# A change to a kernel

A Trainium2 kernel in raw Bass. Each change is traced through the code before it is run; then its result is given, and at the end why.

## The inputs

From the reference program:

~~~python
D_MODEL = 1024
BATCH = 1
SEQ = 128
DEPTH = 1
DEC_BATCH = 1
DEC_SEQ = 512
PAST_LEN = 128
GRID_W = 64
HEAD_DIM = 64
N_HEADS = 12
N_KV_HEADS = 4
GQA_GROUP = N_HEADS // N_KV_HEADS
ATTN_DIM = N_HEADS * HEAD_DIM
KV_DIM = N_KV_HEADS * HEAD_DIM
F_GROUPS = 4
F_HD = 64
F_DIM = F_GROUPS * F_HD
MIX_DIM = F_DIM + ATTN_DIM
IN_DIM = F_DIM + ATTN_DIM + 2 * KV_DIM
WINDOW = 128
Q_BLOCK = 128
ROPE_THETA = 10000.0
N_EXPERTS = 64
TOP_K = 8
N_EXPERT_GROUPS = 8
TOPK_GROUPS = 4
EXPERT_DIM = 256
SHARED_DIM = 256
ROUTED_SCALE = 2.5
MOE_BLOCK = 128
EPS = 1e-6
kernel_name = 'hybrid_fourier_swa_moe_diffusion_step'
_drawn_inputs = setup_inputs
def setup_inputs(seed: int = 0) -> dict:
    key = jax.random.key(seed)
    ks = jax.random.split(key, 24)
    f32 = jnp.float32
    def nrm(k, shape, scale):
        return jax.random.normal(k, shape, f32) * scale
    D = D_MODEL
    return {
        'x_prompt': nrm(ks[0], (BATCH, SEQ, D), 1.0),
        'x_sample': nrm(ks[1], (DEC_BATCH, DEC_SEQ, D), 1.0),
        'cache_k': nrm(ks[2], (DEC_BATCH, DEPTH, PAST_LEN, N_KV_HEADS, HEAD_DIM), 1.0),
        'cache_v': nrm(ks[3], (DEC_BATCH, DEPTH, PAST_LEN, N_KV_HEADS, HEAD_DIM), 1.0),
        'c': nrm(ks[4], (DEC_BATCH, D), 1.0),
        'c_ctx': nrm(ks[5], (D,), 1.0),
        'w_mod': nrm(ks[6], (DEPTH, D, 6 * D), 0.5 * D ** -0.5),
        'b_mod': nrm(ks[7], (DEPTH, 6 * D), 0.02),
        'norm1': 1.0 + nrm(ks[8], (DEPTH, D), 0.05),
        'w_in': nrm(ks[9], (DEPTH, D, IN_DIM), D ** -0.5),
        'w_fourier': nrm(ks[10], (DEPTH, F_GROUPS, F_HD, F_HD), F_HD ** -0.5),
        'sink': nrm(ks[11], (DEPTH, N_HEADS), 0.5),
        'w_out': nrm(ks[12], (DEPTH, MIX_DIM, D), MIX_DIM ** -0.5),
        'norm2': 1.0 + nrm(ks[13], (DEPTH, D), 0.05),
        'w_router': nrm(ks[14], (DEPTH, D, N_EXPERTS), D ** -0.5),
        'router_bias': nrm(ks[15], (DEPTH, N_EXPERTS), 0.01),
        'w_gate': nrm(ks[16], (DEPTH, N_EXPERTS, D, EXPERT_DIM), D ** -0.5),
        'w_up': nrm(ks[17], (DEPTH, N_EXPERTS, D, EXPERT_DIM), D ** -0.5),
        'w_down': nrm(ks[18], (DEPTH, N_EXPERTS, EXPERT_DIM, D), EXPERT_DIM ** -0.5),
        'ws_gate': nrm(ks[19], (DEPTH, D, SHARED_DIM), D ** -0.5),
        'ws_up': nrm(ks[20], (DEPTH, D, SHARED_DIM), D ** -0.5),
        'ws_down': nrm(ks[21], (DEPTH, SHARED_DIM, D), SHARED_DIM ** -0.5),
        'norm_f': 1.0 + nrm(ks[22], (D,), 0.05),
    }
def setup_inputs(seed=0):
    import zlib
    import numpy as np
    out = dict(_drawn_inputs(seed))
    spreads = {}
    factors = {'sink': 8.0}
    for name, (base, spread) in spreads.items():
        noise = np.random.default_rng([zlib.crc32(name.encode()), seed]).standard_normal(out[name].shape)
        drawn = base * np.exp(spread * noise) if base else spread * noise
        out[name] = __import__('jax').numpy.asarray(drawn.astype(out[name].dtype))
    for name, factor in factors.items():
        out[name] = (out[name] * factor).astype(out[name].dtype)
    return out
~~~

## The kernel

This version passes the check below. Parts that the changes do not touch are left out, as marked.

~~~python
from contextlib import ExitStack
import numpy as np
import concourse.bass as bass
from concourse import mybir
F32 = mybir.dt.float32
BF16 = mybir.dt.bfloat16
I32 = mybir.dt.int32
U32 = mybir.dt.uint32
ALU = mybir.AluOpType
ACT = mybir.ActivationFunctionType
AX = mybir.AxisListType.X
P = 128
D = 1024
KD = D // P
LAT = 4
T = 1 + LAT
NTOK = T * P
# ... lines 18 to 22 left out
E = 64
TOPK = 8
# ... lines 25 to 29 left out
R = 32
# ... lines 31 to 48 left out
NQ = len(TILES) // 4
LAST = tuple((FIRST[n] + UNITS[r] - 1) // 4 for n, r in enumerate(ORDER))
XGROUPS = 14
XBLK = 4 * XGROUPS
NT = NQ + XBLK
SLOTS = 5
RBUF = 2 * SLOTS
NROW = NTOK * TOPK
SLOT = 6144
# ... lines 58 to 87 left out
    for half, where in ((0, pos // 64), (1, pos % 64)):
# ... lines 89 to 114 left out
def build(nc, x_prompt, x_sample, cache_k, cache_v, c, c_ctx, w_mod, b_mod, norm1, w_in, w_fourier, sink,
# ... lines 116 to 118 left out
    with ctx:
        def sb(name, shape, dt=F32):
            return ctx.enter_context(nc.sbuf_tensor(name, shape, dt))
        def sem(name):
            return ctx.enter_context(nc.semaphore(name))
        h2_dram = nc.dram_tensor("h2_rows", (NTOK, ROW), F32, kind="Internal").ap()
        y_dram = nc.dram_tensor("expert_rows", (NROW, D), F32, kind="Internal").ap()
        mod_dram = nc.dram_tensor("mod_rows", (6, 2, D), F32, kind="Internal").ap()
        ring = sb("ring", [P, 4 * SLOT])
        xs = sb("xs", [P, T, D])
        reg_h = sb("reg_h", [P, 5120])
        reg_p = sb("reg_p", [P, 7680])
        reg_b = sb("reg_b", [P, 6144])
        reg_y = sb("reg_y", [P, 2560])
        def view(reg, off, *dims):
            n = int(np.prod(dims))
            v = reg[:, off:off + n]
            if len(dims) == 2:
                v = v.rearrange("p (a b) -> p a b", a=dims[0])
            if len(dims) == 3:
                v = v.rearrange("p (a b c) -> p a b c", a=dims[0], b=dims[1])
            return v
        def slot(s):
            return s * SLOT
# ... lines 143 to 168 left out
        folded = view(ring, slot(2) + 2048, 4, FD)
        pairs = view(ring, slot(2) + 3072, 2, FD)
        m_cs = view(reg_b, 4864, 2, 2, P)
        g1bc = view(ring, slot(0) + 4096, 2, D)
        a2bc = view(ring, slot(1) + 4096, 2, D)
        sh2bc = view(reg_b, 2048, 2, D)
        n2bc = view(reg_b, 4096, D)
        g2bc = view(reg_b, 0, 2, D)
        nfbc = view(reg_b, 2048, D)
# ... lines 178 to 180 left out
        a_oh = [halves(reg_h, 2176 + 512 * i, TOPK * P).rearrange("p (k q) -> p k q", k=TOPK) for i in range(2)]
        x2_tmp = view(reg_p, 5632, D)
        sg_up = [view(reg_b, 5120 + F * (t % 4), F) for t in range(T)]
        up = view(reg_b, 3072, 2, F)
        sh_tmp = view(reg_y, 1024, D)
        h2row = view(reg_y, 0, 2, D)
        b_oh = [halves(reg, off, 2 * TOPK * NT).rearrange("p (k v b) -> p k v b", k=TOPK, v=2)
                for reg, off in ((reg_h, 4224), (reg_y, 0))]
        hits = [halves(reg, off, TOPK * NT).rearrange("p (k b) -> p k b", k=TOPK) for reg, off in ((reg_h, 3200), (reg_y, 1024))]
        row_p = view(reg_h, 3712, NT)
        tile_i = view(reg_h, 3840, NT).bitcast(U32)
        xg = view(reg_h, 0, 2, ROW)
        xg_t = view(reg_h, 2176, 2, KD * P)
        hh = view(reg_h, 4224, 2, F)
        sg = view(reg_p, 6144, 2, F)
        gm = view(reg_p, 6656, T, E)
# ... lines 197 to 202 stand in the diff
        onesb = sb("onesb", [P, P], BF16)
        upper = sb("upper", [P, P], BF16)
        marks = sb("marks", [P, P], BF16)
        tiles = sb("tiles", [E, 4 * NQ])
        cv = sb("cv", [P, 2, KD])
        cw = sb("cw", [P, 2, KD])
        silu_w = view(reg_b, 5888, KD, R)
# ... lines 210 to 214 left out
        mod_rows = [view(reg_p, 6656, 512), view(reg_p, 7168, 512), view(reg_b, 5376, 512)]
        pieces = [view(ring, slot(2), 2048), view(ring, slot(2) + 2048, 2048), view(ring, slot(2) + 4096, 2048),
                  view(ring, s3 + 2048, 2048), view(ring, s3 + 4096, 2048), view(reg_b, 0, 2048), view(reg_b, 2048, 2048),
# ... lines 218 to 242 left out
        ecol = view(reg_b, 3904, NT)
# ... lines 244 to 262 left out
        row_i = sb("row_i", [P, NT], U32)
        tok_i = sb("tok_i", [P, NT], U32)
        tokc = sb("tokc", [P, 2], U32)
        rowc = sb("rowc", [P, 2], U32)
        bank = [ctx.enter_context(nc.psum_tensor(f"bank{i}", [P, 512], F32)) for i in range(8)]
# ... lines 268 to 349 left out
        s_gu = [sem(f"gate_up_slot{i}_then_rows_in") for i in range(SLOTS)]
        s_dn = [sem(f"down_slot{i}_then_rows_in") for i in range(SLOTS)]
# ... lines 352 to 356 left out
        s_tab = sem("tables_ready")
# ... lines 358 to 361 left out
        s_sht = sem("shared_h_transposed")
# ... lines 363 to 365 left out
        s_shx = sem("shared_added")
        s_xg = [sem(f"gathered{i}") for i in range(2)]
        s_idx = sem("pool_index_copied")
# ... lines 369 to 372 left out
        s_g = sem("block_gate_up_done")
# ... lines 374 to 377 left out
        s_y = sem("block_down_done")
        s_ya = sem("block_y_by_act")
        s_yb = sem("block_y_by_dve")
        s_yo = [sem(f"scattered{i}") for i in range(2)]
# ... lines 382 to 387 stand in the diff
        s_x3 = sem("x3_ready")
        s_fin = sem("outputs_ready")
        s_out = sem("outputs_out")
        s_nf = sem("final_norm_in")
# ... lines 392 to 402 left out
        homes = (view(ring, slot(3), SLOT), view(ring, slot(0), SLOT), view(ring, slot(1), SLOT), view(reg_p, 0, SLOT),
                 view(ring, slot(2), SLOT))
        def gate_up_in(n):
            return s_gu[n % SLOTS], 32 * (n // SLOTS + 1)
        def down_in(n):
            return s_dn[n % SLOTS], 16 * (n // SLOTS + 1)
        def at_least(eng, s, value):
            if not isinstance(value, int) or value > 0:
                eng.wait_ge(s, value)
        def w_gu(home):
            return home[:, 0:4096].rearrange("p (w k f) -> p k w f", w=2, k=KD)
        def w_dn(home):
# ... lines 415 to 426 stand in the diff
                return s_fr, t + 1
# ... lines 428 to 433 stand in the diff
        wu_v = w_up.rearrange("l e (p k) f -> (l e) p (k f)", p=P)
        wd_v = w_down.rearrange("l e (p k) n -> (l e) p (k n)", p=P)
        wmod_v = w_mod[0].rearrange("(p k) n -> p k n", p=P)
        win_v = w_in[0].rearrange("(k p) n -> p k n", p=P)
        wout_f = w_out[0, 0:FD].rearrange("(k p) n -> p k n", p=P)
        wout_a = w_out[0, FD:D].rearrange("(a b g d) n -> b d a g n", a=2, b=2, g=3)
        @block.sync
        def _(sp):
# ... lines 442 to 445 left out
            for n in range(4):
                sp.dma_start(view(ring, slot(n // 2) + 2 * PROJ * (n % 2), 2, PROJ), win_v[:, 2 * n:2 * n + 2, :])\
                  .then_inc(s_win[n], 16)
                if n == 1:
                    sp.dma_start(xs[:, 1, :], x_sample[0, 0:P]).then_inc(s_x, 16)
            sp.dma_start(xs[:, 2:T, :], x_sample[0, P:LAT * P].rearrange("(t p) d -> p t d", p=P)).then_inc(s_xl, 16)
# ... lines 452 to 462 left out
            def mod_rows_out(q):
                sp.wait_ge(s_mrow, q + 1)
                for j in range(4):
                    sp.dma_start(mod_dram[2 * q + j // 2, :, 512 * (j % 2):512 * (j % 2) + 512],
                                 mod_rows[q][R * j:R * j + 2, :]).then_inc(s_mout, 16)
            sp.wait_ge(s_mpe, 3 * KD - 2)
            sp.dma_start(ring[:, slot(2):slot(2) + 12 * P], dft_c).then_inc(s_ring[2], 16)
# ... lines 470 to 475 left out
            for b in range(2):
                half = slice(64 * b, 64 * b + 64)
                sp.dma_start(wout[0][half, 2:4, :], wout_a[b, :, 0, 0:2, :]).then_inc(s_ring[0], 16)
                sp.dma_start(wout[1][half, 0, :], wout_a[b, :, 0, 2, :]).then_inc(s_ring[1], 16)
                sp.dma_start(wout[1][half, 1:4, :], wout_a[b, :, 1, :, :]).then_inc(s_ring[1], 16)
            sp.wait_ge(s_mout, 8 * 16)
            def broadcast(to, row, s):
                sp.dma_start(to, row.to_broadcast([P, D])).then_inc(s, 16)
# ... lines 484 to 497 left out
            def load_down(n, e):
                sp.dma_start(homes[n % SLOTS][:, 4096:SLOT], rows_of(wd_v, e)).then_inc(s_dn[n % SLOTS], 16)
            o = slot(SHARED)
            sp.dma_start(ring[:, o:o + 2048], ws_gate[0].rearrange("(p k) f -> p (k f)", p=P)).then_inc(s_ring[SHARED], 16)
            sp.dma_start(ring[:, o + 2048:o + 4096], ws_up[0].rearrange("(p k) f -> p (k f)", p=P)).then_inc(s_ring[SHARED], 16)
            sp.dma_start(ring[:, o + 4096:o + SLOT], ws_down[0].rearrange("(p k) n -> p (k n)", p=P)).then_inc(s_ring[SHARED], 16)
# ... lines 504 to 512 left out
            e = {n: sp.value_load(eid[0:1, n:n + 1], min_val=0, max_val=E - 1) for n in range(FIXED, SLOTS)}
# ... lines 514 to 520 left out
            sp.wait_ge(s_xg[0], 16)
# ... lines 522 to 524 left out
            for n in range(SLOTS, E + 1):
                if n < E:
                    e[n] = sp.value_load(eid[0:1, n:n + 1], min_val=0, max_val=E - 1)
                    sp.wait_ge(s_g, LAST[n - SLOTS] + 1)
                    load_gate_up(n, e[n])
                if n > SLOTS:
                    sp.wait_ge(s_y, LAST[n - 1 - SLOTS] + 1)
                    load_down(n - 1, e[n - 1])
            sp.wait_ge(s_trip, 1)
            groups = sp.value_load(trip[0:1, 0:1], min_val=0, max_val=XGROUPS)
            with sp.Fori(0, XGROUPS) as i:
                with sp.If(i < groups):
                    for j in range(4):
                        x = sp.value_load(eid[0:1, bass.ds(i * 4 + E + j, 1)], min_val=0, max_val=E - 1)
                        sp.wait_ge(s_y, i * 4 + NQ + j)
# ... lines 540 to 550 stand in the diff
                src = y_dram[t * P * TOPK:(t + 1) * P * TOPK, :].rearrange("(k p) d -> p k d", k=TOPK)
                k = PART[j]
                if n < 4 * T - 1:
                    sp.dma_start(token_rows(n), src[:, k:k + 2, :]).then_inc(rows_in(n)[0], 16)
# ... lines 555 to 557 left out
            for t in range(T):
                sp.wait_ge(s_fin, t + 1)
                dst = y_prompt[0] if t == 0 else y_sample[0, (t - 1) * P:t * P, :]
                sp.dma_start(dst, xs[:, t, :]).then_inc(s_out, 16)
# ... lines 562 to 564 left out
        def _(pool):
# ... lines 566 to 587 left out
            for cond in range(2):
                pool.tensor_tensor(a2bc[:, cond, :], a2bc[:, cond, :], n2bc, ALU.mult).then_inc(s_a2, 1)
            for cond in range(2):
                pool.wait_ge(s_a2, cond + 1)
                pool.tensor_tensor(a2bc[:, cond, :], a2bc[:, cond, :], n2bc, ALU.add).then_inc(s_a2, 1)
            for t in range(T - 1):
                pool.wait_ge(s_x2, 2 * t + 2)
                pool.tensor_tensor(xs[:, t, :], xs[:, t, :], x2_tmp, ALU.add).then_inc(s_x2r, 1)
# ... lines 596 to 598 left out
            for t in range(T):
                pool.wait_ge(s_shs, t + 1)
                pool.tensor_tensor(sg_up[t], sg_up[t], up[:, t % 2, :], ALU.mult).then_inc(s_shh, 1)
            pool.wait_ge(s_tab, 1)
            for b in range(2):
                pool.tensor_copy(tokc[:, b:b + 1], tok_i[:, b:b + 1]).then_inc(s_idx, 1)
# ... lines 605 to 607 left out
            def gather(p):
                pool.indirect_dma_start(out=xg[:, p, :], out_offset=None, in_=h2_dram,
                                        in_offset=bass.IndirectOffsetOnAxis(ap=tokc[:, p:p + 1], axis=0),
                                        bounds_check=NTOK - 1, oob_is_err=False).then_inc(s_xg[p], 16)
            def scatter(cb, p, copied, earlier):
                at_least(pool, s_yo[p], earlier)
                pool.sem_inc(s_pool, 1)
                pool.tensor_copy(rowc[:, p:p + 1], row_i[:, bass.ds(cb, 1)]).then_inc(s_idx, 1)
                pool.wait_ge(s_ya, cb + 1)
                pool.wait_ge(s_yb, cb + 1)
                pool.wait_ge(s_idx, copied)
                pool.sem_inc(s_pool, 1)
                pool.indirect_dma_start(out=y_dram, out_offset=bass.IndirectOffsetOnAxis(ap=rowc[:, p:p + 1], axis=0),
                                        in_=yb[:, p, :], in_offset=None,
                                        bounds_check=NROW - 1, oob_is_err=False).then_inc(s_yo[p], 16)
            COPIES = 2 * NQ
            pool.wait_ge(s_idx, 2)
            gather(0)
            gather(1)
            copies = [2]
            def next_gather(b):
                if b < NQ:
                    pool.wait_ge(s_xt, b - 1)
                    pool.wait_ge(s_gc, b - 1)
                    pool.tensor_copy(tokc[:, b % 2:b % 2 + 1], tok_i[:, b:b + 1]).then_inc(s_idx, 1)
                    copies[0] += 1
                    pool.wait_ge(s_idx, copies[0])
# ... lines 635 to 641 stand in the diff
                if b:
                    next_scatter(b - 2)
# ... lines 644 to 650 stand in the diff
                with pool.If(i < groups):
                    for j in range(4):
                        b, done = i * 4 + NQ + j, i * 8 + COPIES + 2 * j
# ... lines 654 to 666 stand in the diff
            def link(ins):
                n_chain[0] += 1
                ins.then_inc(s_ac, 1)
                act.wait_ge(s_ac, n_chain[0])
# ... lines 671 to 673 left out
            act.dma_start(xs[:, 0, :], x_prompt[0]).then_inc(s_xp, 16)
            act.wait_ge(s_c, 32)
            act.activation(cw[:], cv[:], ACT.Exp, scale=-1.0).then_inc(s_cexp, 1)
            act.wait_ge(s_clr, 5)
            for q in range(1, 3):
                for j in range(4):
                    act.dma_start(mod_rows[q][R * j:R * j + 2, :],
                                  b_mod[0:1, 2048 * q + 512 * j:2048 * q + 512 * j + 512].to_broadcast([2, 512])).then_inc(s_bias, 16)
            def squares(first, end, count):
                for t in range(first, end):
                    last = act.activation(view(reg_p, 4864, D), xs[:, t, :], ACT.Square, accum_out=ssq[:, t:t + 1])
# ... lines 685 to 688 left out
                act.activation(rstd[:, first:end], ssq[:, first:end], ACT.Sqrt, scale=1.0 / D, bias=eps[:]).then_inc(s_std, 1)
# ... lines 690 to 692 left out
            def h1_half(t):
# ... lines 694 to 696 left out
                for k in range(4):
                    cond = min(t, 1)
                    last = act.activation(h1t[:, k, t * P:(t + 1) * P], bank[2][:, k * P:(k + 1) * P], ACT.Identity,
                                          scale=a1[:, k, cond:cond + 1], bias=sh1[:, k, cond:cond + 1])
# ... lines 701 to 803 left out
            def logit_exp(t):
                act.wait_ge(s_r, t + 1)
                act.activation(sig[:, t, :], bank[6 + t % 2][:, 0:E], ACT.Exp, scale=-1.0).then_inc(s_re, 1)
            def shared_silu(t):
# ... lines 808 to 810 left out
                if t == T - 1:
                    act.wait_ge(s_sht, 1)
                act.copy(up[:, t % 2, :], bank[2 + t % 2][:, F:2 * F])
                act.activation(sg_up[t], bank[2 + t % 2][:, 0:F], ACT.Silu).then_inc(s_shs, 1)
            for t in range(T):
# ... lines 816 to 820 left out
                act.dma_start(h2_dram[t * P:(t + 1) * P, 0:D], h2row[:, t % 2, :]).then_inc(s_h2o[t % 2], 16)
# ... lines 822 to 826 left out
            act.dma_start(nfbc, norm_f.rearrange("(a n) -> a n", a=1).to_broadcast([P, D])).then_inc(s_nf, 16)
            def shared_h_t(t):
                act.wait_ge(s_sht, t + 1)
                if t >= 2:
                    act.wait_ge(s_shd, t - 1)
                act.copy(h_t[:, t % 2, :], bank[4][:, 0:2 * P]).then_inc(s_she, 1)
# ... lines 833 to 835 left out
            act.dma_start(h2_dram[:, D:ROW].rearrange("(t p) e -> p t e", t=T), gm).then_inc(s_gmo, 16)
            act.wait_ge(s_rt, 4)
            act.copy(eid[:, 0:E], bank[7][0:1, 256:256 + E]).then_inc(s_eid, 1)
            def rows_of(t):
# ... lines 840 to 842 left out
                with nc.allow_low_precision("zeros and multiples of 128 up to 5120 are exact"):
                    for k in range(TOPK):
                        last = act.activation(b_oh[t % 2][:, k, 0, :], hits[t % 2][:, k, :], ACT.Copy,
                                              scale=float((t * TOPK + k) * P - NROW))
# ... lines 847 to 857 left out
            shared_h_t(2)
            def xt_half(b, p, source=bank[0]):
                act.wait_ge(s_xt, b + 1)
                act.copy(xg_t[:, p, 0:512], source[:, :]).then_inc(s_xa, 1)
# ... lines 862 to 872 stand in the diff
            shared_h_t(4)
            xt_half(1, 1)
            def silu(b, p):
                act.wait_ge(s_g, b + 1)
# ... lines 877 to 889 stand in the diff
                h_t_out(b, 0)
                for n in range(b + 2, min(b + 4, NQ)):
                    xt_half(n, n % 2, bank[xt_banks(n)[0]])
                if b + 1 < NQ:
                    h_t_out(b + 1, 1)
            y_out(NQ - 1)
            act.wait_ge(s_trip, 1)
            groups = act.value_load(trip[0:1, 0:1], min_val=0, max_val=XGROUPS)
            with act.Fori(0, XGROUPS) as i:
# ... lines 899 to 911 stand in the diff
                               scale=1.0 / D, bias=eps[:]).then_inc(s_std, 1)
        @block.vector
        def _(dve):
            n_chain = [0]
            def link(ins):
                n_chain[0] += 1
                ins.then_inc(s_dv, 1)
                dve.wait_ge(s_dv, n_chain[0])
# ... lines 920 to 923 left out
            dve.tensor_tensor(silu_w[:, :, 0:2], cv[:].rearrange("p c k -> p k c"), cw[:].rearrange("p c k -> p k c"), ALU.mult)\
# ... lines 925 to 927 left out
            dve.tensor_scalar(marks[:], ident, BIG, None, ALU.mult)
# ... lines 929 to 931 left out
            def rows(q):
                dve.wait_ge(s_mpe, KD * (q + 1))
                if q:
                    dve.wait_ge(s_bias, 8 * 16)
                    dve.tensor_tensor(mod_rows[q], mod_rows[q], bank[q - 1][:, :], ALU.add).then_inc(s_mrow, 1)
# ... lines 937 to 940 left out
            def xhat(t):
                if t >= 2:
                    dve.wait_ge(s_tr, 2 * (t - 1))
                dve.tensor_scalar(xh[:, t % 2, :], xs[:, t, :], rstd[:, t:t + 1], None, ALU.mult).then_inc(s_xh, 1)
# ... lines 945 to 948 left out
            cols = bank[1][:, :].rearrange("p (k j x) -> p k j x", k=4, j=4)
            for hf in range(2):
# ... lines 951 to 953 left out
                dve.tensor_copy(sh1[:, ks, :], cols[:, :, hf, 0:2]).then_inc(s_a1, 1)
# ... lines 955 to 973 left out
            for t in range(T):
# ... lines 975 to 1003 left out
                if t >= 1:
# ... lines 1005 to 1019 left out
                    dve.tensor_tensor(rq, rq, rtmp, ALU.add).then_inc(s_rot, 1)
# ... lines 1021 to 1044 left out
            def sink_logits(n):
# ... lines 1046 to 1048 left out
                dve.tensor_tensor(den[:, n % 2, :], negm[:, n % 2, :], psink[:, 6 * (n % 2):6 * (n % 2) + 6], ALU.add).then_inc(s_se, 1)
# ... lines 1050 to 1062 left out
            def mix_out(n):
# ... lines 1064 to 1067 left out
                dve.tensor_tensor(mix_t[:, 2 + 3 * a:5 + 3 * a, t * P:(t + 1) * P],
                                  bank[6][:, 0:3 * P].rearrange("p (g q) -> p g q", g=3), recip_t, ALU.mult).then_inc(s_mta, 1)
# ... lines 1070 to 1107 left out
            def gates(t):
                link(dve.scalar_tensor_tensor(gm[:, t, :], sc_hit, HIT, sig[:, t, :], ALU.is_ge, ALU.mult, accum_out=gsum[:, 0:1]))
                link(dve.reciprocal(gsum[:, 1:2], gsum[:, 0:1]))
                dve.tensor_scalar(gm[:, t, :], gm[:, t, :], gsum[:, 1:2], ROUTED, ALU.mult, ALU.mult).then_inc(s_gm, 1)
# ... lines 1112 to 1114 left out
            for t in range(T):
                cond = min(t, 1)
                for hf in range(2):
                    dve.wait_ge(s_op, 2 * t + hf + 1)
                    if t:
                        dve.wait_ge(s_x2r, t)
                    cols = slice(512 * hf, 512 * hf + 512)
# ... lines 1122 to 1126 left out
                if t == T - 1:
                    dve.wait_ge(s_x2, 2 * T)
                    dve.tensor_tensor(xs[:, t, :], xs[:, t, :], x2_tmp, ALU.add).then_inc(s_x2r, 1)
# ... lines 1130 to 1134 left out
                dve.scalar_tensor_tensor(h2row[:, t % 2, :], xs[:, t, :], rstd[:, r], a2bc[:, cond, :],
                                         ALU.mult, ALU.mult).then_inc(s_h2a, 1)
                if t == T - 1:
                    dve.wait_ge(s_h2a, T)
                    dve.tensor_tensor(h2row[:, t % 2, :], h2row[:, t % 2, :], sh2bc[:, cond, :], ALU.add).then_inc(s_h2, 1)
# ... lines 1140 to 1161 left out
            dve.tensor_reduce(rank_e, by_rank[0:E, 2, :], AX, ALU.add).then_inc(s_ecol, 1)
# ... lines 1163 to 1187 left out
            for t in range(T):
# ... lines 1189 to 1193 left out
                with nc.allow_low_precision("zeros, ones and tokens under 128 are exact"):
                    dve.tensor_tensor(hit, iota[:, 0:NT].unsqueeze(1).to_broadcast([P, TOPK, NT]),
                                      block_f[:, t, :].unsqueeze(2).to_broadcast([P, TOPK, NT]), ALU.is_equal).then_inc(s_hit, 1)
                    dve.wait_ge(s_hit, t + 1)
                    dve.tensor_scalar(blocks[:, :, 1, :], hit, scal[:, 0:1], None, ALU.mult)
                    dve.tensor_tensor(place, iota.unsqueeze(1).to_broadcast([P, TOPK, P]),
                                      place_f[:, t, :].unsqueeze(2).to_broadcast([P, TOPK, P]), ALU.is_equal).then_inc(s_oh, 1)
            link(dve.tensor_scalar(x_cmp, xinc, scal[:, 4:5], None, ALU.is_le))
            dve.tensor_reduce(x_e, x_cmp, AX, ALU.add).then_inc(s_ecol, 1)
            dve.wait_ge(s_tb, T)
            link(dve.tensor_copy(row_p, bank[6][:, NT:2 * NT]))
            link(dve.scalar_tensor_tensor(row_i[:], bank[6][:, 0:NT], float(NROW), row_p, ALU.add, ALU.add))
            link(dve.tensor_scalar(tile_i, row_i[:], 10, 7, ALU.logical_shift_right, ALU.logical_shift_left))
            link(dve.tensor_single_scalar(tok_i[:], row_i[:], P - 1, ALU.bitwise_and))
            dve.tensor_tensor(tok_i[:], tok_i[:], tile_i, ALU.bitwise_or).then_inc(s_tab, 1)
            link(dve.tensor_scalar(xall[:], xinc[0:1, E - 1:E], -float(NQ), None, ALU.add))
            link(dve.tensor_scalar(tripf[:], iota[0:1, 0:XGROUPS], 4.0, xall[:], ALU.mult, ALU.is_lt))
            link(dve.tensor_reduce(tripn[:], tripf[:], AX, ALU.add))
            dve.tensor_copy(trip[:], tripn[:])
            dve.wait_ge(s_rt, 5)
            dve.tensor_scalar(eid[:, E:E + XBLK], bank[5][0:1, 0:XBLK], float(E - 1), None, ALU.min).then_inc(s_trip, 1)
            for j in range(4):
                dve.tensor_copy(ecol[R * j:R * j + R, 0:NQ], bank[7][R * j:R * j + R, j * NQ:(j + 1) * NQ])
            link(dve.tensor_copy(ecol[:, NQ:NT], bank[7][:, 4 * NQ:4 * NQ + XBLK]))
            dve.wait_ge(s_g2, 32)
            def shared_sum(t):
                dve.wait_ge(s_shd, t + 1)
                at_least(dve, s_shx, t)
                for hf in range(2):
                    cols = slice(512 * hf, 512 * hf + 512)
                    last = dve.tensor_tensor(sh_tmp[:, cols], bank[SHARED_BANKS[t][hf]][:, :], g2bc[:, min(t, 1), cols], ALU.mult)
                last.then_inc(s_shm, 1)
                dve.wait_ge(s_shm, t + 1)
                dve.tensor_tensor(xs[:, t, :], xs[:, t, :], sh_tmp, ALU.add).then_inc(s_shx, 1)
            def xt_half(b, p, source=bank[1]):
                dve.wait_ge(s_xt, b + 1)
                dve.tensor_copy(xg_t[:, p, 512:1024], source[:, :]).then_inc(s_xb, 1)
            def block_gates(b, p, expert, gate):
# ... lines 1232 to 1242 stand in the diff
                xt_half(b, b % 2, bank[xt_banks(b)[1]])
                block_gates(b, b % 2, ecol[:, b:b + 1], gate_s[:, b:b + 1])
            x_in(0)
            for t in range(2, T):
                shared_sum(t)
            x_in(1)
            def gated(b, p):
                dve.wait_ge(s_sg, b + 1)
# ... lines 1251 to 1262 stand in the diff
                for n in range(b + 2, min(b + 4, NQ)):
                    x_in(n)
            y_out(NQ - 1)
            dve.wait_ge(s_trip, 1)
            groups = dve.value_load(trip[0:1, 0:1], min_val=0, max_val=XGROUPS)
            with dve.Fori(0, XGROUPS) as i:
# ... lines 1269 to 1279 stand in the diff
                r = slice(2 * T + t, 2 * T + t + 1)
                dve.wait_ge(s_std, 3 + T + t + 1)
                link(dve.reciprocal(rstd[:, r], rstd[:, r]))
                dve.scalar_tensor_tensor(xs[:, t, :], xs[:, t, :], rstd[:, r], nfbc, ALU.mult, ALU.mult).then_inc(s_fin, 1)
            def first_rows(t):
                rows = token_rows(4 * t)
                dve.wait_ge(*rows_in(4 * t))
                link(dve.tensor_tensor(rows[:, 0, :], rows[:, 0, :], rows[:, 1, :], ALU.add))
            def second_rows(t):
                half, rows = token_rows(4 * t)[:, 0, :], token_rows(4 * t + 2)
                dve.wait_ge(*rows_in(4 * t + 2))
                link(dve.tensor_tensor(half, half, rows[:, 0, :], ALU.add))
                dve.tensor_tensor(half, half, rows[:, 1, :], ALU.add).then_inc(s_du, 1)
                dve.wait_ge(s_du, t + 1)
            def joined(t):
                half = token_rows(4 * t)[:, 0, :]
                dve.wait_ge(s_tp, 2 * t + 2)
                for hf in range(2):
                    cols = slice(512 * hf, 512 * hf + 512)
# ... lines 1299 to 1307 stand in the diff
                first_rows(t + 1)
                if t:
                    finished(t - 1)
                joined(t)
                second_rows(t + 1)
            t = T - 1
            ahead = token_rows(4 * t)[:, 0, :]
            link(dve.tensor_tensor(ahead, ahead, g2bc[:, 1, :], ALU.mult))
            link(dve.tensor_tensor(xs[:, t, :], xs[:, t, :], ahead, ALU.add))
            finished(T - 2)
# ... lines 1318 to 1325 stand in the diff
        def _(pe):
            def xhat_t(t):
                pe.wait_ge(s_xh, t + 1)
                v = xh[:, t % 2, :].rearrange("p (k q) -> p k q", k=KD)
                for hf in range(2):
                    if t:
                        pe.wait_ge((s_h1a, s_h1b)[hf], t)
                    for k in range(4):
                        last = pe.transpose(bank[2 + hf][:, k * P:(k + 1) * P], v[:, 4 * hf + k, :], ident)
                    last.then_inc(s_tr, 1)
            WIDTHS = (384, 384, FD, 2 * FD)
            def win_part(k, g):
                w = view(ring, slot(k // 4), 4, PROJ)[:, k % 4, :]
# ... lines 1339 to 1490 left out
            def scores(p):
# ... lines 1492 to 1500 left out
                while first < len(keys):
# ... lines 1502 to 1504 left out
                    for b in range(2):
                        half = slice(64 * b, 64 * b + 64)
# ... lines 1507 to 1511 left out
            def out_projection(t, hf):
# ... lines 1513 to 1517 left out
                if t >= 2:
                    pe.wait_ge(s_x2, 2 * (t - 2) + hf + 1)
# ... lines 1520 to 1602 left out
            def gate_up(home, out, x_of, ks=range(KD)):
                w = w_gu(home)
                for k in ks:
                    last = pe.matmul(bank[out][:, :], x_of(k), w[:, k], start=(k == 0), stop=(k == KD - 1))
                return last
# ... lines 1608 to 1612 left out
            def down(home, outs, src):
                w = w_dn(home)
                for hf in range(2):
                    for j in range(2):
                        last = pe.matmul(bank[outs[hf]][:, :], src[:, j * P:(j + 1) * P], w[:, j, 512 * hf:512 * hf + 512],
                                         start=(j == 0), stop=(j == 1))
                return last
            def shared_h_t(t):
                pe.wait_ge(s_shh, t + 1)
                at_least(pe, s_she, t)
                h_transposes(sg_up[t]).then_inc(s_sht, 1)
            def shared_down(t):
# ... lines 1625 to 1627 left out
                down(shared, SHARED_BANKS[t], h_t[:, t % 2, :]).then_inc(s_shd, 1)
# ... lines 1629 to 1701 left out
            def block_transposes(b, p, gathered, banks=(0, 1)):
                pe.wait_ge(s_xg[p], gathered)
                v = xg[:, p, 0:D].rearrange("p (q k) -> p k q", k=KD)
                for k in range(KD):
                    last = pe.transpose(bank[banks[k // 4]][:, (k % 4) * P:(k % 4 + 1) * P], v[:, k, :], ident)
                last.then_inc(s_xt, 1)
            def x_in(b):
                if xt_banks(b)[0] == 5:
                    at_least(pe, s_ya, b - 2)
                    at_least(pe, s_yb, b - 2)
                block_transposes(b, b % 2, 16 * (b // 2 + 1), xt_banks(b))
            def block_h(cb, p):
                pe.wait_ge(s_h, cb + 1)
                at_least(pe, s_he, cb)
                h_transposes(hh[:, p, :]).then_inc(s_ht, 1)
            def block_gate_up(b):
# ... lines 1718 to 1725 left out
                for k in range(KD):
                    for j, n in enumerate(tiles):
                        last = pe.matmul(bank[2 + p][R * j:R * j + R, :], xg_t[:, p, k * P + R * j:k * P + R * j + R],
                                         w_gu(homes[n % SLOTS])[:, k], start=(k == 0), stop=(k == KD - 1))
                last.then_inc(s_g, 1)
            def block_down(b):
                p = b % 2
                tiles = [n for n, u in TILES[4 * b:4 * b + 4]]
# ... lines 1734 to 1740 stand in the diff
                    if FIRST[n] >= 4 * b:
                        pe.wait_ge(*down_in(n))
# ... lines 1743 to 1749 stand in the diff
            shared_h_t(2)
            shared_down(1)
            shared_h_t(3)
            pe.wait_ge(s_tab, 1)
# ... lines 1754 to 1756 left out
            block_transposes(0, 0, 16)
# ... lines 1758 to 1760 left out
            pe.wait_ge(s_xa, 1)
            pe.wait_ge(s_xb, 1)
            block_transposes(1, 1, 16)
            pe.wait_ge(s_shm, T - 1)
# ... lines 1765 to 1772 stand in the diff
                block_h(b, 0)
                if b == 0:
                    pe.wait_ge(s_shm, T)
                for n in range(b + 2, min(b + 4, NQ)):
                    x_in(n)
                if b + 1 < NQ:
                    block_h(b + 1, 1)
            block_down(NQ - 1)
            groups = pe.value_load(trip[0:1, 0:1], min_val=0, max_val=XGROUPS)
            with pe.Fori(0, XGROUPS) as i:
# ... lines 1783 to 1801 stand in the diff
                    for k in range(2):
                        if n == 4 * T - 1 and k == 1:
# ... lines 1804 to 1810 stand in the diff
        "ws_down", "norm_f"]
_OUTS = [("y_prompt", (1, P, D)), ("y_sample", (1, LAT * P, D)), ("new_k", (1, 1, P, NKV, HD)),
         ("new_v", (1, 1, P, NKV, HD))]
def kernel(**inputs):
# ... lines 1815 to 1827 left out
    return tuple(r.results[0][f"out_{name}"] for name, _ in _OUTS)
~~~

## The check

Each version is built for the chip and then run in the instruction-level simulator with its race detector on. The run must end, and the outputs must be finite and agree with the reference within bounds. A version can fail by a data race, a semaphore race, a deadlock, NaN or inf, wrong values, a read of memory that it has not written, or a refusal by the build. The simulator fills memory that was never written with NaN and refuses most reads of bytes that still belong to an earlier tile.

## Change 1, to the kernel above

~~~diff
--- before.py
+++ after.py
@@ -197,6 +197,10 @@
         gate_s = view(reg_p, 6976, NQ + 1)
         gate_x = reg_p[:, 6976 + NQ:6976 + NQ + 1]
         yb = view(reg_y, 0, 2, D)
+        token_hit = view(reg_b, 5120, T, P)
+        token_at = view(reg_b, 4944, T)
+        gated_sum = view(reg_h, 0, D)
+        squared = view(reg_h, D, D)
         h_t = view(reg_y, 2048, 2, 2 * P)
         keep = sb("keep", [P, C_N])
         ident, ones, iota = keep[:, C_ID:C_ID + P], keep[:, C_ONE:C_ONE + P], keep[:, C_IOTA:C_IOTA + P]
@@ -382,6 +386,8 @@
         s_gc = sem("block_gates_ready")
         s_rowl = sem("last_token_row_in")
         s_du = sem("second_rows_summed_by_dve")
+        s_zero = sem("zero_rows_ready")
+        s_kept = sem("kept_block_tokens_ready")
         s_fr = sem("token_rows_read")
         s_tp = sem("token_rows_summed_by_pe")
         s_tq = sem("pe_sums_read")
@@ -415,12 +421,13 @@
             return home[:, 4096:SLOT].rearrange("p (k n) -> p k n", k=2)
         n_even, n_odd = (NQ + 1) // 2, NQ // 2
         PART = (0, 4, 2, 6)
+        ROWS_AT = tuple(slot(s) + 2048 * i for s in (0, 2, 3) for i in range(3)) + (slot(1),)
         def token_rows(n):
-            return view(ring, 2048 * (n % RBUF), 2, D)
+            return view(ring, ROWS_AT[n % RBUF], 2, D)
+        ROWS_BY = ((s_gu, 0), (s_gu, 1), (s_gu, 4), (s_dn, 0), (s_dn, 1), (s_dn, 4), (s_gu, 2), (s_gu, 3), (s_dn, 2), (s_dn, 3))
         def rows_in(n):
-            i = n % RBUF
-            s, each = (s_gu[i], 32) if i < SLOTS else (s_dn[i - SLOTS], 16)
-            return s, each * len(range(i % SLOTS, E, SLOTS)) + 16 * (n // RBUF + 1)
+            by, i = ROWS_BY[n % RBUF]
+            return by[i], (32 if by is s_gu else 16) * len(range(i, E, SLOTS)) + 16 * (n // RBUF + 1)
         def freed(n):
             t, j = divmod(n, 4)
             if j == 0:
@@ -428,6 +435,11 @@
             if j == 2:
                 return s_du, t + 1
             return s_tp, 2 * t + j // 2 + 1
+        KEPT = NQ - 1
+        def scattered(b):
+            return 16 * (b // 2) + (16 if b % 2 == 0 else 0)
+        def y_banks(b):
+            return (0, 1) if b == KEPT - 1 else (5, 6)
         def xt_banks(b):
             return (5, 6) if b >= 2 and b % 2 == 0 else (0, 1)
         wg_v = w_gate.rearrange("l e (p k) f -> (l e) p (k f)", p=P)
@@ -540,11 +552,15 @@
                         sp.dma_start(homes[0][:, 0:2048], rows_of(wg_v, x)).then_inc(s_xw, 16)
                         sp.dma_start(homes[0][:, 2048:4096], rows_of(wu_v, x)).then_inc(s_xw, 16)
                         sp.dma_start(homes[0][:, 4096:SLOT], rows_of(wd_v, x)).then_inc(s_xw, 16)
-            sp.wait_ge(s_y, groups * 4 + NQ)
-            sp.wait_ge(s_yo[0], groups * 64 + 16 * n_even)
-            sp.wait_ge(s_yo[1], 16 * n_odd)
+            sp.wait_ge(s_y, KEPT)
+            sp.wait_ge(s_yo[0], 16 * n_even)
+            sp.wait_ge(s_yo[1], groups * 64 + 16 * n_odd)
             for n in range(4 * T):
                 t, j = divmod(n, 4)
+                if n == 6:
+                    sp.wait_ge(s_g, NQ)
+                if n == 8:
+                    sp.wait_ge(s_y, NQ)
                 if n >= RBUF:
                     s, value = freed(n - RBUF)
                     sp.wait_ge(s, value)
@@ -635,7 +651,17 @@
                     gather(b % 2)
             def next_scatter(b):
                 copies[0] += 1
-                scatter(b, b % 2, copies[0], 16 * (b // 2))
+                scatter(b, b % 2, copies[0], scattered(b))
+            pool.wait_ge(s_shx, T)
+            pool.wait_ge(s_tab, 1)
+            pool.memset(yb[:, 0, :], 0.0).then_inc(s_zero, 1)
+            pool.tensor_copy(rowc[:, 0:1], row_i[:, KEPT:KEPT + 1]).then_inc(s_idx, 1)
+            copies[0] += 1
+            pool.wait_ge(s_idx, copies[0])
+            pool.wait_ge(s_zero, 1)
+            pool.indirect_dma_start(out=y_dram, out_offset=bass.IndirectOffsetOnAxis(ap=rowc[:, 0:1], axis=0),
+                                    in_=yb[:, 0, :], in_offset=None,
+                                    bounds_check=NROW - 1, oob_is_err=False).then_inc(s_yo[0], 16)
             next_gather(2)
             next_gather(3)
             for b in range(0, NQ, 2):
@@ -644,7 +670,6 @@
                     next_scatter(b - 1)
                 next_gather(b + 4)
                 next_gather(b + 5)
-            next_scatter(NQ - 1)
             pool.wait_ge(s_trip, 1)
             groups = pool.value_load(trip[0:1, 0:1], min_val=0, max_val=XGROUPS)
             with pool.Fori(0, XGROUPS) as i:
@@ -654,13 +679,13 @@
                         pool.wait_ge(s_xt, b)
                         pool.wait_ge(s_gc, b)
                         pool.sem_inc(s_pool, 1)
-                        pool.tensor_copy(tokc[:, 0:1], tok_i[:, bass.ds(b, 1)]).then_inc(s_idx, 1)
+                        pool.tensor_copy(tokc[:, 1:2], tok_i[:, bass.ds(b, 1)]).then_inc(s_idx, 1)
                         pool.wait_ge(s_idx, done + 1)
                         pool.sem_inc(s_pool, 1)
-                        gather(0)
-                        scatter(b, 0, done + 2, i * 64 + 16 * (n_even + j))
-            pool.wait_ge(s_xg[0], groups * 64 + 16 * n_even)
-            pool.wait_ge(s_xg[1], 16 * n_odd)
+                        gather(1)
+                        scatter(b, 1, done + 2, i * 64 + 16 * (n_odd + j))
+            pool.wait_ge(s_xg[0], 16 * n_even)
+            pool.wait_ge(s_xg[1], groups * 64 + 16 * n_odd)
         @block.scalar
         def _(act):
             n_chain = [0]
@@ -862,11 +887,11 @@
             def h_t_out(cb, p):
                 act.wait_ge(s_ht, cb + 1)
                 act.copy(h_t[:, p, :], bank[4][:, 0:2 * P]).then_inc(s_he, 1)
-            def y_half(cb, p, scattered, gate):
+            def y_half(cb, p, scattered, gate, source=5):
                 act.wait_ge(s_y, cb + 1)
                 at_least(act, s_yo[p], scattered)
                 act.wait_ge(s_gc, cb + 1)
-                act.activation(yb[:, p, 0:512], bank[5][:, :], ACT.Copy, scale=gate).then_inc(s_ya, 1)
+                act.activation(yb[:, p, 0:512], bank[source][:, :], ACT.Copy, scale=gate).then_inc(s_ya, 1)
             act.wait_ge(s_tab, 1)
             xt_half(0, 0)
             shared_h_t(3)
@@ -877,13 +902,15 @@
                 at_least(act, s_h, b - 1)
                 act.activation(sg[:, p, :], bank[2 + p][:, 0:F], ACT.Silu).then_inc(s_sg, 1)
             def y_out(b):
-                y_half(b, b % 2, 16 * (b // 2), gate_s[:, b:b + 1])
+                y_half(b, b % 2, scattered(b), gate_s[:, b:b + 1], y_banks(b)[0])
             act.wait_ge(s_shx, T)
             for b in range(0, NQ, 2):
                 if b:
                     y_out(b - 2)
+                if b == KEPT:
+                    y_out(b - 1)
                 silu(b, 0)
-                if b:
+                if b and b < KEPT:
                     y_out(b - 1)
                 if b + 1 < NQ:
                     silu(b + 1, 1)
@@ -899,13 +926,13 @@
                 with act.If(i < groups):
                     for j in range(4):
                         b = i * 4 + NQ + j
-                        xt_half(b, 0)
-                        silu(b, 0)
-                        h_t_out(b, 0)
-                        y_half(b, 0, i * 64 + 16 * (n_even + j), gate_x)
+                        xt_half(b, 1)
+                        silu(b, 1)
+                        h_t_out(b, 1)
+                        y_half(b, 1, i * 64 + 16 * (n_odd + j), gate_x)
             for t in range(T):
                 act.wait_ge(s_x3, t + 1)
-                act.activation(yb[:, 1, :], xs[:, t, :], ACT.Square,
+                act.activation(squared, xs[:, t, :], ACT.Square,
                                accum_out=ssq[:, 2 * T + t:2 * T + t + 1]).then_inc(s_ssq, 1)
                 act.wait_ge(s_ssq, 3 + T + t + 1)
                 act.activation(rstd[:, 2 * T + t:2 * T + t + 1], ssq[:, 2 * T + t:2 * T + t + 1], ACT.Sqrt,
@@ -1232,11 +1259,11 @@
                 dve.wait_ge(s_xt, b + 1)
                 dve.scalar_tensor_tensor(pick[:, p, :], iota[:, 0:E], expert, xg[:, p, D:ROW], ALU.is_equal, ALU.mult,
                                          accum_out=gate).then_inc(s_gc, 1)
-            def y_half(cb, p, scattered, gate):
+            def y_half(cb, p, scattered, gate, source=6):
                 dve.wait_ge(s_y, cb + 1)
                 at_least(dve, s_yo[p], scattered)
                 dve.wait_ge(s_gc, cb + 1)
-                dve.tensor_scalar(yb[:, p, 512:1024], bank[6][:, :], gate, None, ALU.mult).then_inc(s_yb, 1)
+                dve.tensor_scalar(yb[:, p, 512:1024], bank[source][:, :], gate, None, ALU.mult).then_inc(s_yb, 1)
             shared_sum(0)
             shared_sum(1)
             def x_in(b):
@@ -1251,12 +1278,25 @@
                 at_least(dve, s_ht, b - 1)
                 dve.tensor_tensor(hh[:, p, :], sg[:, p, :], bank[2 + p][:, F:2 * F], ALU.mult).then_inc(s_h, 1)
             def y_out(b):
-                y_half(b, b % 2, 16 * (b // 2), gate_s[:, b:b + 1])
+                y_half(b, b % 2, scattered(b), gate_s[:, b:b + 1], y_banks(b)[1])
+            def kept_tokens():
+                dve.wait_ge(s_sht, T)
+                kept = slice(KEPT, KEPT + 1)
+                for t in range(T):
+                    last = dve.tensor_scalar(token_at[:, t:t + 1], tok_i[:, kept], float(-t * P), None, ALU.add)
+                link(last)
+                for t in range(T):
+                    last = dve.tensor_scalar(token_hit[:, t, :], iota, token_at[:, t:t + 1], None, ALU.is_equal)
+                last.then_inc(s_kept, 1)
             for b in range(0, NQ, 2):
+                if b == 4:
+                    kept_tokens()
                 if b:
                     y_out(b - 2)
+                if b == KEPT:
+                    y_out(b - 1)
                 gated(b, 0)
-                if b:
+                if b and b < KEPT:
                     y_out(b - 1)
                 if b + 1 < NQ:
                     gated(b + 1, 1)
@@ -1269,11 +1309,11 @@
                 with dve.If(i < groups):
                     for j in range(4):
                         b = i * 4 + NQ + j
-                        xt_half(b, 0)
+                        xt_half(b, 1)
                         dve.wait_ge(s_ya, b)
-                        block_gates(b, 0, ecol[:, bass.ds(b, 1)], gate_x)
-                        gated(b, 0)
-                        y_half(b, 0, i * 64 + 16 * (n_even + j), gate_x)
+                        block_gates(b, 1, ecol[:, bass.ds(b, 1)], gate_x)
+                        gated(b, 1)
+                        y_half(b, 1, i * 64 + 16 * (n_odd + j), gate_x)
             dve.wait_ge(s_nf, 16)
             dve.wait_ge(s_shx, T)
             def finished(t):
@@ -1299,9 +1339,9 @@
                     last = dve.tensor_tensor(half[:, cols], half[:, cols], bank[2 * (t % 2) + hf][:, :], ALU.add)
                 last.then_inc(s_tq, 1)
                 dve.wait_ge(s_tq, t + 1)
-                dve.tensor_tensor(yb[:, 0, :], half, g2bc[:, min(t, 1), :], ALU.mult).then_inc(s_fr, 1)
+                dve.tensor_tensor(gated_sum, half, g2bc[:, min(t, 1), :], ALU.mult).then_inc(s_fr, 1)
                 dve.wait_ge(s_fr, t + 1)
-                dve.tensor_tensor(xs[:, t, :], xs[:, t, :], yb[:, 0, :], ALU.add).then_inc(s_x3, 1)
+                dve.tensor_tensor(xs[:, t, :], xs[:, t, :], gated_sum, ALU.add).then_inc(s_x3, 1)
             first_rows(0)
             second_rows(0)
             for t in range(T - 1):
@@ -1318,8 +1358,8 @@
             dve.wait_ge(s_tp, 2 * T)
             for hf in range(2):
                 cols = slice(512 * hf, 512 * hf + 512)
-                link(dve.tensor_tensor(yb[:, 0, cols], bank[2 * (t % 2) + hf][:, :], g2bc[:, 1, cols], ALU.mult))
-                last = dve.tensor_tensor(xs[:, t, cols], xs[:, t, cols], yb[:, 0, cols], ALU.add)
+                link(dve.tensor_tensor(gated_sum[:, cols], bank[2 * (t % 2) + hf][:, :], g2bc[:, 1, cols], ALU.mult))
+                last = dve.tensor_tensor(xs[:, t, cols], xs[:, t, cols], gated_sum[:, cols], ALU.add)
             last.then_inc(s_x3, 1)
             finished(T - 1)
         @block.tensor
@@ -1734,7 +1774,7 @@
                 pe.wait_ge(s_he, b + 1)
                 at_least(pe, s_ya, b)
                 at_least(pe, s_yb, b)
-                if b % 2 == 0:
+                if b % 2 == 0 or b == KEPT - 1:
                     pe.wait_ge(s_xa, min(b + 3, NQ))
                     pe.wait_ge(s_xb, min(b + 3, NQ))
                 for n in sorted(set(tiles)):
@@ -1743,7 +1783,7 @@
                 for hf in range(2):
                     for i in range(2):
                         for j, n in enumerate(tiles):
-                            last = pe.matmul(bank[5 + hf][R * j:R * j + R, :], h_t[:, p, i * P + R * j:i * P + R * j + R],
+                            last = pe.matmul(bank[y_banks(b)[hf]][R * j:R * j + R, :], h_t[:, p, i * P + R * j:i * P + R * j + R],
                                              w_dn(homes[n % SLOTS])[:, i, 512 * hf:512 * hf + 512], start=(i == 0), stop=(i == 1))
                 last.then_inc(s_y, 1)
             shared_down(0)
@@ -1765,8 +1805,10 @@
             for b in range(0, NQ, 2):
                 if b:
                     block_down(b - 2)
+                if b == KEPT:
+                    block_down(b - 1)
                 block_gate_up(b)
-                if b:
+                if b and b < KEPT:
                     block_down(b - 1)
                 if b + 1 < NQ:
                     block_gate_up(b + 1)
@@ -1783,19 +1825,24 @@
                 with pe.If(i < groups):
                     for j in range(4):
                         b = i * 4 + NQ + j
-                        block_transposes(b, 0, i * 64 + 16 * (n_even + j + 1))
+                        block_transposes(b, 1, i * 64 + 16 * (n_odd + j + 1))
                         pe.wait_ge(s_xa, b + 1)
                         pe.wait_ge(s_xb, b + 1)
                         pe.wait_ge(s_xw, i * 192 + 48 * (j + 1))
-                        gate_up(homes[0], 2, lambda k: xg_t[:, 0, k * P:(k + 1) * P]).then_inc(s_g, 1)
-                        block_h(b, 0)
+                        gate_up(homes[0], 3, lambda k: xg_t[:, 1, k * P:(k + 1) * P]).then_inc(s_g, 1)
+                        block_h(b, 1)
                         pe.wait_ge(s_he, b + 1)
                         pe.wait_ge(s_ya, b)
                         pe.wait_ge(s_yb, b)
-                        down(homes[0], (5, 6), h_t[:, 0, :]).then_inc(s_y, 1)
+                        down(homes[0], (5, 6), h_t[:, 1, :]).then_inc(s_y, 1)
+            pe.wait_ge(s_kept, 1)
+            pe.wait_ge(s_ya, NQ)
+            pe.wait_ge(s_yb, NQ)
             for t in range(T):
                 if t >= 2:
                     pe.wait_ge(s_tq, t - 1)
+                for hf in range(2):
+                    pe.matmul(bank[2 * (t % 2) + hf][:, :], token_hit[:, t, :], yb[:, 0, 512 * hf:512 * hf + 512], start=True, stop=False)
                 for i in range(2):
                     n = 4 * t + 1 + 2 * i
                     pe.wait_ge(*rows_in(n))
@@ -1804,7 +1851,7 @@
                             pe.wait_ge(s_rowl, 16)
                         for hf in range(2):
                             last = pe.matmul(bank[2 * (t % 2) + hf][:, :], ident, token_rows(n)[:, k, 512 * hf:512 * hf + 512],
-                                             start=(i == 0 and k == 0), stop=(i == 1 and k == 1))
+                                             start=False, stop=(i == 1 and k == 1))
                     last.then_inc(s_tp, 1)
 _INS = ["x_prompt", "x_sample", "cache_k", "cache_v", "c", "c_ctx", "w_mod", "b_mod", "norm1", "w_in", "w_fourier",
         "sink", "w_out", "norm2", "w_router", "router_bias", "w_gate", "w_up", "w_down", "ws_gate", "ws_up",
~~~

### Trace

1. The diff, hunk by hunk.
 - Views: `token_hit` (reg_b 5120–5759), `token_at` (reg_b 4944–4948), `gated_sum` (reg_h 0–1023), `squared` (reg_h 1024–2047).
 - Semaphores `s_zero`, `s_kept`.
 - `ROWS_AT`, `ROWS_BY`: new ring places and semaphores for token rows.
 - `KEPT`, `scattered`, `y_banks`.
 - SP: tail waits now `s_y` KEPT, `s_yo[0]`, `s_yo[1]`, plus waits at n = 6 and 8.
 - Pool: zero rows scattered first, last scatter removed, extra blocks moved to buffer 1.
 - ACT and DVE: `y_half` takes a bank, KEPT−1 is read out earlier, extras use p = 1, `kept_tokens` added, scratch moved off `yb`.
 - PE: KEPT−1 goes to banks 0 and 1, extras use bank 3, the tail gains token_hit matmuls.

2. Is the arithmetic equivalent? The kept block's rows in `y_dram` become zeros, and `pe.matmul(..., token_hit[:, t, :], yb[:, 0, ...], start=True)` adds sum over p of hit[p,q]·yb[p,:]. For row (8t+k)·128+q, `tok_i` is 128t+q, so `token_at` is q for that t and the one-hot is right. A padding row has row_i 5120, tok 5<<7 = 640, and `token_at` 640, 512, 384, 256, 128. None is in 0..127, so it adds nothing. `iota` is 128 wide, as its broadcast to [P, TOPK, P] shows. Padding rows of `yb` hold results of stale gathered rows. These must be finite because 0·NaN would spread. The gather's stale bytes are older rows or earlier reg_h contents, all passing through the same silu as before. Nothing printed makes them NaN.

3. Do the scatter counts agree? b runs 0,2,…, and `b == KEPT` is reached only for odd NQ, which puts KEPT in buffer 0. The NQ line is printed but TILES is not; `gate_x` and the old use of n_even from buffer 0 fit odd NQ. `s_yo[0]`: one zero scatter plus blocks 0..KEPT−2 even, (NQ−1)/2, gives n_even in total. `s_yo[1]`: n_odd plus 4 per group. SP waits 16·n_even and 64·groups+16·n_odd, which agree.

4. Buffer 0 reuse: `scattered(0)` = 16, so block 0's `yb` write waits for the zero rows; `scattered(2)` = 32; `scattered(KEPT)` = 16·n_even. Odd blocks: b=1 gives 0, b=3 gives 16. `rowc[:,0]` is overwritten only after `at_least(pool, s_yo[p], earlier)` with the same values. `s_idx`: 2, then 3 for the zero copy, NQ−2 gathers and NQ−1 scatters, total 2·NQ = COPIES. The extras' `done` bases hold.

5. Can the memset of `yb[:, 0, :]` race or hang? reg_y 0–1023 was `h2row` and a `b_oh`; `s_tab` follows `s_tb` T on DVE, and `s_shx` T covers `sh_tmp`. For a hang, `s_shx` T would have to need gather 2. DVE sums tiles 2..4 after x_in(0); PE's x_in(2) comes after `s_shm` T; ACT's shared_h_t(4) precedes xt_half(1,1). Gathers 0 and 1 are already issued, so no cycle.

6. Banks 0 and 1 as KEPT−1's output. `block_down(KEPT-1)` waits `s_xa`, `s_xb` for min(KEPT+2, NQ) = NQ, so every transposed half is read out. xt_half(KEPT) sits in iteration KEPT−2 on ACT and DVE, earlier than this. It waits `s_ya` KEPT−1, given by y_out(KEPT−2), which both readers issue before y_out(KEPT−1). `block_down(KEPT)` then waits `s_ya` KEPT, so banks 0 and 1 are read before the extras' transposes or tail matmuls that follow it in PE order. Does gate_up(KEPT), now behind that down, starve a loader? load_down(61) waits only `s_y` of LAST[56] and follows load_gate_up(62), which waits `s_g` of LAST[57]; earlier blocks supply both.

7. Extras in buffer 1, first trip b = NQ: Pool waits `s_xt` NQ and `s_gc` NQ before overwriting `tokc[:,1]` and `xg[:,1]`. The PE gather count is 16·(n_odd+1). Writes to `xg_t`, `sg`, `hh`, `h_t` and bank 3 follow the previous block's down, which waited `s_he`; the Trainium skill's TensorE page says matmuls start and complete in program order. On the last trip j=3 the scatter waits i·64+16·(n_odd+3). `gate_x` is rewritten only after `s_ya` b. `yb[:,0]` is untouched by extras.

8. Do token rows overwrite weights still needed? Places 0–2 are slot 0, 3–5 slot 2, 6–8 slot 3, 9 slot 1. Homes: n%5 = 0 slot 3, 1 slot 0, 2 slot 1, 3 reg_p, 4 slot 2. Rows 0–5 load after `s_y` KEPT, when blocks below KEPT are done. That needs the kept block to use only experts 62 and 63 (slot 1, reg_p). UNITS and TILES are left out. `ROWS_BY` agrees with that layout: indices 2 and 3 of `s_gu` are used at n = 6, 7 after `s_g` NQ, and of `s_dn` at n = 8, 9 after `s_y` NQ. PE's waits on those loads are thus past before row increments arrive. Row 9 in slot 1 follows `s_y` NQ too. Extras' slot 3 use is over because `s_yo[1]` includes their scatters. The thresholds 32·len or 16·len over range(i, 64, 5) equal all weight loads of that slot; a second lap adds 16.

9. Tail scratch. `gated_sum` and `squared` overlay both `xg` buffers. DVE writes after `s_tp`, which follows PE's transposes and gather waits; its own `block_gates` precede. ACT's `squared` follows `s_x3`. `s_fr` still marks the read of `half`. PE waits `s_kept`, `s_ya` NQ and `s_yb` NQ, so `yb[:,0]`, banks 0–3 and `token_hit` are ready. Each accumulation bank has one start=True, with s_tq t−1 guarding reuse at t = 2..4.

10. `token_hit` overlays `sg_up` (5120–6143). `kept_tokens` waits `s_sht` T, after every transpose of sg_up, and PE reaches that before DVE's b = 4. `token_at` at 4944 lies past ecol (3904+NT, NT at most 128) and in the dead n2bc; other reg_b views are left out. `tok_i` is U32 read by a float add into fp32: the Trainium skill's VectorE page says integer operands are converted, exact below 2^24. The scalar is fp32 [P,1], legal. Fp32 matmul operands match the `ident` sum.

11. Weighing: no printed line leaves a count, bank or buffer open. The riskiest access is rows 0–9 landing in ring slots before the kept block ends, closed by `sp.wait_ge(s_g, NQ)`, `sp.wait_ge(s_y, NQ)` and the slot choice, subject to the unprinted tile table. The forecast is that the version passes.

Verdict before the run: it passes the check (chance of passing: 77 in 100).

### Result

The version passed the check. It also gave the right result on a Trainium2 chip.

## Why change 1 passed

A near version failed with a semaphore race:

~~~text
SemaphoreRace: SP (I-1414) increments semaphore 199:gate_up_slot3_then_rows_in from 416 to 432 and is not ordered after PE (I-10305)'s wait for it >= 416, which can be met by SP (I-1275) (incremented it to 400), SP (I-1276) (incremented it to 416) and also by SP (I-1276) (incremented it to 416) and this update: on hardware the wait may pass after either.
~~~

From that version to this one:

~~~diff
--- before.py
+++ after.py
@@ -425,8 +425,8 @@
         def token_rows(n):
             return view(ring, ROWS_AT[n % RBUF], 2, D)
+        ROWS_BY = ((s_gu, 0), (s_gu, 1), (s_gu, 4), (s_dn, 0), (s_dn, 1), (s_dn, 4), (s_gu, 2), (s_gu, 3), (s_dn, 2), (s_dn, 3))
         def rows_in(n):
-            i = n % RBUF
-            s, each = (s_gu[i], 32) if i < SLOTS else (s_dn[i - SLOTS], 16)
-            return s, each * len(range(i % SLOTS, E, SLOTS)) + 16 * (n // RBUF + 1)
+            by, i = ROWS_BY[n % RBUF]
+            return by[i], (32 if by is s_gu else 16) * len(range(i, E, SLOTS)) + 16 * (n // RBUF + 1)
         def freed(n):
             t, j = divmod(n, 4)
@@ -558,5 +558,7 @@
             for n in range(4 * T):
                 t, j = divmod(n, 4)
-                if n == RBUF - 1:
+                if n == 6:
+                    sp.wait_ge(s_g, NQ)
+                if n == 8:
                     sp.wait_ge(s_y, NQ)
                 if n >= RBUF:
~~~

The easiest place to break was a row load that shares a semaphore with a weight load. Expert 63's gate and up loads end `s_gu[3]` at 32·13 = 416, and `gate_up_in(63)` asks for 416. PE's wait for it most likely belongs to the kept block, which `sp.wait_ge(s_y, KEPT)` does not cover.

In the near version `rows_in(n)` took `s_gu[i]` with i = n % RBUF, so row load 3 raised `s_gu[3]` from 416 to 432 at a point where no SP wait covered that block. That matches the message: SP I-1414 makes that step, and PE I-10305's wait for 416 may pass after I-1276 or after it.

Now `ROWS_BY` gives loads 0 to 5 the semaphores of indices 0, 1 and 4. `s_gu[2]` and `s_gu[3]` serve loads 6 and 7, behind `sp.wait_ge(s_g, NQ)`; `s_dn[2]` and `s_dn[3]` serve loads 8 and 9, behind `sp.wait_ge(s_y, NQ)`. PE reaches either count only after the matching weight waits.

The deciding rule, from the message: a semaphore must not be raised further until a wait that the raise could satisfy is known to have passed, or the increments that the wait counts are known to have landed. The near version names only slot 3; a similar fault on `s_dn[2]` or `s_dn[3]` is not run.

The trace in hindsight. Step 8 decided it: it paired the order in `ROWS_BY` with the two SP waits and concluded that PE's weight waits are past before the row increments come. That is the place the near version broke.

Step 8 assumed that the kept block uses only experts 62 and 63, from the left-out tile table; the pass is consistent with that, and the near version's wait for 416 fits expert 63. Step 10's claim that PE reaches the transposes before DVE's b = 4 rests partly on left-out lines, and step 2's finite padding rows on a guess. The simulator pass settles both for the simulator, and the chip gave the right result too.

To carry over. When new loads reuse a semaphore that already counts earlier loads, check for each reuse that the issuing queue has waited on something that only follows the last wait for the old count, or only follows the increments that make up that count.
